# A change to a kernel

A Trainium2 kernel in raw Bass. Each change is traced through the code before it is run; then its result is given, and at the end why.

## The inputs

From the reference program:

~~~python
D_MODEL = 1024
BATCH = 1
SEQ = 256
DEPTH = 2
N_HEADS_A = 8
HEAD_DIM_A = 64
KV_LATENT = 256
IDX_HEADS = 8
IDX_DIM = 64
TOPK_MAX = 256
Q_BLOCK = 128
SSM_D_INNER = 1024
SSM_HEADS = 16
SSM_HEAD_DIM = SSM_D_INNER // SSM_HEADS
SSM_GROUPS = 2
SSM_STATE = 128
SSM_CONV = 4
SSM_CHUNK = 128
SC_WIDTH = D_MODEL
SC_CONV = 3
D_FF = -(-8 * D_MODEL // (3 * 256)) * 256
EPS = 1e-6
A_SIZES = (N_HEADS_A * HEAD_DIM_A, KV_LATENT, IDX_HEADS * IDX_DIM, IDX_DIM, IDX_HEADS)
B_SIZES = (SSM_D_INNER, SSM_D_INNER + 2 * SSM_GROUPS * SSM_STATE, SSM_HEADS)
D_IN_EVEN = sum(A_SIZES) + sum(B_SIZES)
D_OUT_EVEN = N_HEADS_A * HEAD_DIM_A + SSM_D_INNER
DEPTH_2 = 1
HEAD_DIM = 64
FOX_HEADS = 8
SWA_HEADS = 8
SWA_KV_HEADS = 2
SWA_GROUP = SWA_HEADS // SWA_KV_HEADS
WINDOW = 128
ROPE_THETA = 10000.0
N_GROUPS = 8
EXPERTS_PER_GROUP = 8
N_EXPERTS = N_GROUPS * EXPERTS_PER_GROUP
TOP_K = 2
D_EXPERT = D_MODEL // 2
MOE_BLOCK = 128
FOX_W = FOX_HEADS * HEAD_DIM
N_IN = sum(IN_SPLITS)
def setup_inputs(seed=0):
    out = dict(first_inputs(seed))
    for name, value in second_inputs(seed + 1).items():
        if name != "x":
            out[name + "_2"] = value
    return out
def setup_inputs(seed=0):
    import zlib
    import numpy as np
    out = dict(_drawn_inputs(seed))
    spreads = {}
    factors = {'l0_kv_norm': 5.283,
     'l1_ffn_norm': 3.944,
     'b_gate_2': 8.0,
     'attn_sinks_2': 5.156,
     'b_group_2': 8.0,
     'b_expert_2': 7.894,
     'l0_conv_b': 2.671,
     'l0_ssm_norm': 3.369}
    for name, (base, spread) in spreads.items():
        noise = np.random.default_rng([zlib.crc32(name.encode()), seed]).standard_normal(out[name].shape)
        drawn = base * np.exp(spread * noise) if base else spread * noise
        out[name] = __import__('jax').numpy.asarray(drawn.astype(out[name].dtype))
    for name, factor in factors.items():
        out[name] = (out[name] * factor).astype(out[name].dtype)
    return out
~~~

## The kernel

This version passes the check below. Parts that the changes do not touch are left out, as marked.

~~~python
from contextlib import ExitStack
import numpy as np
import concourse.bass as bass
from concourse import mybir
F32 = mybir.dt.float32
F32R = mybir.dt.float32r
I32 = mybir.dt.int32
ALU = mybir.AluOpType
ACT = mybir.ActivationFunctionType
AX_X = mybir.AxisListType.X
P = 128
T = 256
NT = T // P
D = 1024
KD = D // P
# ... lines 16 to 34 left out
CAP = 64
SLOTS = 6
SLOT = 4096
X_SLOTS = 10
# ... lines 39 to 63 left out
class PsumOrder:
    def __init__(self, tile_ready, act_drained, dve_drained):
        self.tile_ready = tile_ready
        self.sem = {"act": act_drained, "dve": dve_drained}
# ... lines 68 to 73 left out
        bank = self.cursor % 8
# ... lines 75 to 79 left out
        assert name not in self.info, name
# ... lines 81 to 88 left out
        for name, before in pairs:
# ... lines 90 to 101 left out
    def emptied_as(self, *names):
        counts = sorted(self.info[name][2] for name in names)
# ... lines 104 to 107 left out
    def bank(self, name):
        return self.place[name][0]
    def ready(self, name):
        return self.tile_ready, self.info[name][1]
# ... lines 112 to 115 left out
        before = self.place[name][1]
        if before is None or before not in self.info:
# ... lines 118 to 124 left out
        self.last = [None] * SLOTS
        self.unit = {}
    def add(self, name, n_dma, release, slot=None):
        if slot is None:
            slot, self.next = self.next % SLOTS, self.next + 1
        before = self.last[slot]
        self.dmas[slot] += n_dma
        self.unit[name] = (slot, before, 16 * self.dmas[slot])
        self.last[slot] = release
# ... lines 134 to 145 left out
    def add(self, name, words, release, at=None):
# ... lines 147 to 158 left out
        last = {}
# ... lines 160 to 165 left out
        self.eng, self.sem, self.base = eng, sem, 0
# ... lines 167 to 172 left out
        self.groups, self.experts = registers["groups"], registers["experts"]
        self.units, self.sent, self.halves_out, self.late, self.landings = (
            registers.get(name) for name in ("units", "sent", "halves_out", "late", "landings"))
def program(nc, d, out):
    with ExitStack() as ctx:
        def sb(name, shape, dt=F32):
            return ctx.enter_context(nc.sbuf_tensor(name, shape, dt))
        def sem(name):
            return ctx.enter_context(nc.semaphore(name))
        small = sb("small", [P, N_SMALL])
        pos = sb("pos", [P, NT], I32)
        passes_i = sb("passes_i", [P, 1], I32)
# ... lines 185 to 188 left out
        with ExitStack() as float32_names:
            ring, xn, xnT, arena = [float32_names.enter_context(nc.sbuf_tensor(name, shape, F32)) for name, shape in (
# ... lines 191 to 212 left out
        def c(name, a=None, b=None):
            at, width = AT[name]
            a, b = (0, width) if a is None else (a, a + 1 if b is None else b)
            return small[:, at + a:at + b]
        ident, tri, strict, ones = c("ident"), c("tri"), c("strict"), c("ones")
# ... lines 218 to 250 left out
        sp = few(7, NT * 16)
# ... lines 252 to 256 left out
        XN_LO = {0: xn_r, 1: xn_r, 2: xn_lo_f, 3: xn_r, 4: xn_r}
# ... lines 258 to 284 left out
        sel_g = carve(NT, P)
# ... lines 286 to 288 left out
        SPARE = arena_at[0]
        SPARE_WORDS = 6 * D_EXPERT
# ... lines 291 to 293 left out
        X_FIRST = SPARE + SPARE_WORDS
        assert X_FIRST + 2 * SLOT <= squares_at
        assert squares_at <= ARENA - 2 * SLOT
        X_ARENA = (ARENA - SLOT, X_FIRST, X_FIRST + SLOT, ARENA - 2 * SLOT)
        spare_tail = part(xnT[:, :, :].rearrange("p k t -> p (k t)"), KD * CAP, (SLOT - SPARE_WORDS,))
        xg = part(xnT[:, :, :].rearrange("p k t -> p (k t)"), 0, (KD, CAP))
# ... lines 300 to 303 left out
        g_eq, g_first, g_hot_9 = few(NT, 8), few(NT), few(NT, 9)
        g_hot = g_hot_9[:, :, 0:8]
# ... lines 306 to 309 left out
        gate8, rank8, rank = few(NT, 8), few(NT, 8), few(NT)
        most, passes_f = few(1), few(1)
        last_ss, last_m = few(NT, 2), few(NT)
        gate_s = few(PER_GROUP)
        psum = ctx.enter_context(nc.psum_tensor("psum", [P, 8, 512], F32))
# ... lines 315 to 321 left out
        x_landed = [sem(f"x_landed{i}") for i in range(X_SLOTS - SLOTS)]
# ... lines 323 to 348 left out
        x_final, scaled_ready = sem("x_final"), sem("scaled_ready")
        y_gated = sem("y_gated")
        r_sub, r_exp, r_gate, r_pass = sem("r_sub"), sem("r_exp"), sem("r_gate"), sem("r_pass")
# ... lines 352 to 357 stand in the diff
        out_ready, out_sent = sem("out_ready"), sem("out_sent")
        m_y_half, m_first_part = sem("m_y_half"), sem("m_first_part")
        late_landed = [sem(f"late_landed{i}") for i in range(5)]
        x_gained, out_scaled = sem("x_gained"), sem("out_scaled")
        O = PsumOrder(tile_ready, act_drained, dve_drained)
# ... lines 363 to 367 left out
        def logit_tiles(pair):
# ... lines 369 to 490 left out
        W = WeightRing(landed)
        S = SplitOrder(W, w_high, w_low)
        for n, last, width, at in (("misc", "ik", N_MISC, HIGH_IN), ("iq", "iq1", 512, None), ("q", "q1", 512, None),
                                   ("xb0", "xb1", 512, HIGH_IN), ("kv", "v1", 0, None), ("xb1", "xb3", 512, None),
                                   ("xb2", "xb5", 512, HIGH_IN), ("z0", "z10", 512, None),
                                   ("z1", "z11", 512, None)):
# ... lines 497 to 510 left out
        def plan_ffn_weights(n):
            for j in range(NF):
                first = W.next
# ... lines 514 to 525 left out
        for i, (n, last, width) in enumerate((("fq", "fq1", 512), ("fk", "fk1", 512), ("fv", "fv1", 512),
                                              ("misc2", "misc2_1", 264), ("sq", "sq1", 512), ("gf0", "gf1", 512),
                                              ("gf1", "gf3", 512), ("gs0", "gs1", 512), ("gs1", "gs3", 512))):
# ... lines 529 to 534 left out
        MOE = [("w1", 0), ("w3", 0)]
# ... lines 536 to 538 left out
        NM = len(MOE)
# ... lines 540 to 545 left out
        FIRST = W.next
        X_PLACE = [X_ARENA[0]] + [-1 - (FIRST + i) % SLOTS for i in range(4)] + [X_ARENA[1], X_ARENA[2]] + [
            -1 - (FIRST + i) % SLOTS for i in (4, 5)] + [X_ARENA[3]]
        assert len(X_PLACE) == X_SLOTS
        FFN1_DONE, FOX_BRANCH, SWA_BRANCH, FIRST_ROWS, LAST_ROWS = (
            O.ready("ffn1_11"), W.last[FIRST % SLOTS], W.last[(FIRST + 2) % SLOTS], W.last[(FIRST + 4) % SLOTS], O.ready("out2_11"))
        assert W.last[(FIRST + 5) % SLOTS] == LAST_ROWS and W.last[(FIRST + 3) % SLOTS] == SWA_BRANCH
        X_FREE = [FFN1_DONE, FOX_BRANCH, FOX_BRANCH, SWA_BRANCH, SWA_BRANCH, SWA_BRANCH, SWA_BRANCH, FIRST_ROWS, LAST_ROWS, LAST_ROWS]
# ... lines 554 to 559 left out
        TRANSFERS, LAST_TRANSFERS = [("w13", 0)], []
# ... lines 561 to 566 left out
        LAST_TRANSFERS = [m for m in TRANSFERS if m not in LAST_TRANSFERS] + LAST_TRANSFERS
# ... lines 568 to 586 left out
        PARTS, Q = 4, SLOT // 4
        SPARE_UNIT = X_SLOTS
        FIRST_BUFFER = [u if u <= X_SLOTS else (u - X_SLOTS - 1) % X_SLOTS for u in range(NM)]
        IN_PARTS = [(X_SLOTS + 1, X_SLOTS + 2), (X_SLOTS + 3, X_SLOTS + 4)]
        PIECES = {ND - 2: [(0, SLOT), (SLOT, TWO)],
                  ND - 1: [(0, 2 * Q), (2 * Q, 4 * Q), (4 * Q, 6 * Q), (6 * Q, 7 * Q), (7 * Q, 8 * Q)]}
        LATE = {late: n for n, late in enumerate((i, w0) for i in PIECES for w0, _ in PIECES[i] if w0)}
        def hidden_T(final, e):
            return hT_late[:, e - FIRST_LATE, :, :] if final and e >= FIRST_LATE else hT[:, e % 2, :, :]
        def x_words(i, a, b):
            if i == SPARE_UNIT:
# ... lines 598 to 606 stand in the diff
            if i == SPARE_UNIT:
                return spare_landed, 0
            at = X_PLACE[i]
            if at < 0:
# ... lines 611 to 618 stand in the diff
            return psum[:, O.bank(name), :]
        def bank2(name, w=T):
            return bank(name)[:, 0:2 * w].rearrange("p (a b) -> p a b", a=2)
# ... lines 622 to 632 left out
        NORMS = {0: 0, 1: 1, 2: 2, 3: 3, "first": 4, 4: 5, 5: 6, "last": 7}
        GAIN = ["attn_norm", "ffn_norm", "l1_norm", "ffn1_norm", "attn2_norm", "moe_norm"]
        def gain(n, k):
            return gain4[:, k:k + 1] if n == 4 else c(GAIN[n], k)
        KINDS = {"mla": 0, "fox": 1, "swa": 2}
        NU = len(UNITS)
        H_BANK, Y_BANK, T_BANK, SMALL_BANK, XG_BANK, S_BANK = (0, 1), (4, 5), 6, 7, 3, (2, 3, 7, 4)
        def hi_lo_passes(x_hi, x_lo, u_hi, u_lo):
            return ((x_hi, u_hi), (x_hi, u_lo), (x_lo, u_hi))
        @block.sync
        def _(sp):
            sp.dma_start(small[:, 0:N_FIRST], d["small"][:, 0:N_FIRST]).then_inc(small_in, 16)
            for tc in range(NT):
# ... lines 646 to 656 left out
            def ffn(n, w):
                for j in range(FFN_RING):
                    load(f"ffn{n}_{j}", (ring[:, FFN_SLOT[n][j], 0:FFN_WORDS], w[j]))
                with sp.Fori(1, NF // FFN_RING) as i:
                    for b in range(FFN_RING):
                        sp.wait_ge(ffn_part, i * FFN_RING + (n * (NF - 1) + b - FFN_RING + 1))
                        sp.dma_start(ring[:, FFN_SLOT[n][b], 0:FFN_WORDS],
                                     w[bass.ds(i * FFN_RING + b, 1)].rearrange("a p n -> p (a n)")).then_inc(landed[FFN_SLOT[n][b]], 16)
# ... lines 665 to 688 left out
            sp.dma_start(norm_row[:, :], d["final_norm"].to_broadcast([P, D])).then_inc(row_in, 16)
# ... lines 690 to 699 left out
            def part_load(u, a, b):
                i = FIRST_BUFFER[u]
                sp.dma_start(x_words(i, a, b), weight_rows(MOE[u], a, b)).then_inc(x_sem(i)[0], 16)
            def double_load(i, double, group):
# ... lines 704 to 707 left out
                if isinstance(group, int):
                    w = d[kind][group * count + n]
                else:
                    w = d[kind][bass.ds(group[kind] + n, 1)].rearrange("a p n -> p (a n)")
                sp.dma_start(words, w).then_inc(landing, 16)
            def spare_load():
                for a, b in ((0, SPARE_WORDS), (SPARE_WORDS, SLOT)):
                    part_load(SPARE_UNIT, a, b)
            sp.wait_ge(*X_FREE[0])
            part_load(0, 0, SLOT)
            load("pf", (ring[:, W.slot("pf"), :], d["proj"][0]))
            load("ps", (ring[:, W.slot("ps"), :], d["proj"][1]))
# ... lines 720 to 726 stand in the diff
            spare_load()
            sp.wait_ge(r_pass, 1)
            passes = sp.value_load(passes_i[0:1, 0:1], min_val=1, max_val=T // CAP)
            with sp.Fori(0, passes) as p:
                units, parts = sp.snap(p * PASS), sp.snap(p * (len(IN_PARTS) * (PARTS - 1)))
                for pair, released in enumerate(IN_PARTS):
                    for i in range(PARTS):
                        if i < PARTS - 1:
                            sp.wait_ge(m_first_part, parts + (pair * (PARTS - 1) + i + 1))
                        else:
                            sp.wait_ge(m_unit, units + (2 * pair + 2))
# ... lines 738 to 757 left out
                for i in range(KEEP, ND):
# ... lines 759 to 761 left out
                    else:
                        _, pair = LAST_TRANSFERS[i]
                        words, rows = DOUBLE_WORDS[i % KEEP], d["w2"][(N_GROUPS - 1) * (PER_GROUP // 2) + pair]
                        for w0, w1 in PIECES[i]:
                            landing = late_landed[LATE[i, w0]] if w0 else x_sem(DOUBLES[i % KEEP][0])[0]
                            sp.dma_start(words[:, w0:w1], rows[:, w0:w1]).then_inc(landing, 16)
# ... lines 768 to 774 stand in the diff
            sp.dma_start(norm_row[:, :], d["final_norm2"].to_broadcast([P, D])).then_inc(row_in, 16)
            for tc in range(NT):
                sp.wait_ge(out_ready, tc + 1)
# ... lines 778 to 781 left out
        def _(pe):
# ... lines 783 to 787 left out
            def end(name, ins):
                seen[0] += 1
                assert O.ready(name)[1] == seen[0], name
                ins.then_inc(tile_ready, 1)
# ... lines 792 to 818 left out
            def halves(unit):
# ... lines 820 to 828 left out
            def project_pair(dst, n_norm, u, columns_of):
                first = hi_lo_passes(xnT_r, XN_LO[n_norm], *u)
                pe.wait_ge(x_high, 4 * n_norm + 1)
                for i, (a, w) in enumerate(first):
                    if i == 2:
                        pe.wait_ge(f_low, n_norm * KD + 1)
                    for m in range(2):
                        at = columns_of(0, m)
                        mm(dst[:, m * T:(m + 1) * T], w[:, at:at + P], a[:, 0, :], start=(i == 0 and m == 0), stop=False,
                           skip_group_check=True)
# ... lines 839 to 960 left out
            def ffn(n, before):
# ... lines 962 to 968 left out
                def gate_up_row(b, slot, m, k):
                    u_hi, u_lo = unit(b, slot)
                    at = (m * KD + k) * P
                    mm(gu[b % 2][m], u_hi[:, at:at + P], both_halves[:, :, k, :], start=(k == 0), stop=(k == KD - 1),
                       skip_group_check=True)
                    return mm(gu[b % 2][m][:, 1, :], u_lo[:, at:at + P], xnT_r[:, k, :], start=False, stop=(k == KD - 1),
                              skip_group_check=True)
# ... lines 976 to 995 left out
                for m in range(2):
                    row = slice(m * KD * P, m * KD * P + P)
# ... lines 998 to 1000 left out
                for m in range(2):
                    row = slice(m * KD * P, m * KD * P + P)
                    mm(gu[0][m][:, 1, :], u_hi[:, row], XN_LO[2 * n + 1][:, 0, :], start=False, stop=False,
                       skip_group_check=True)
# ... lines 1005 to 1313 left out
            def branch_half(n, j, m):
                name, first = f"{n}{j}", 0 if n == "pf" else 4
# ... lines 1316 to 1333 left out
            pe.wait_ge(*O.drained("swa_o5"))
# ... lines 1335 to 1337 left out
            def occupy(n):
                for _ in range(n):
                    mm(bank("idle").rearrange("p (a b) -> p a b", a=4), ident, ident.unsqueeze(1).to_broadcast([P, 4, P]),
                       start=True, stop=True)
# ... lines 1342 to 1386 left out
            route(1, 1)
            occupy(2)
# ... lines 1389 to 1398 stand in the diff
                else:
                    double, _ = double_of(final, unit)
# ... lines 1401 to 1404 left out
            def unit_words(first, final, unit, a, b):
                if first:
                    return x_words(FIRST_BUFFER[MOE.index(unit)], a, b)
                double, at = double_of(final, unit)
                return DOUBLE_WORDS[double % KEEP][:, at + a:at + b]
            def gate_and_up(was, first, final, e, between):
                pe.wait_ge(*unit_landed(was, first, final, ("w1", e)))
                if first:
                    pe.wait_ge(*unit_landed(was, first, final, ("w3", e)))
# ... lines 1414 to 1433 left out
            def expert_out(was, first, final, e, between):
                pe.wait_ge(*unit_landed(was, first, final, ("w2", e)))
# ... lines 1436 to 1438 left out
                for h in range(2):
                    if h == 1:
                        between()
                    for j in range(NE):
                        if final and e == E7 and h == 1 and j == NE // 2:
                            send_last(was, 0)
                        side, word = j % 2 * CAP, (h * NE + j) * 512
                        double, at = double_of(final, ("w2", e))
                        late = LATE.get((double, at + word)) if final else None
                        if late is not None:
                            pe.wait_ge(late_landed[late], was.late + 16)
                        last = mm(psum[side:side + CAP, Y_BANK[h], :], hidden_T(final, e)[:, j, :],
                                  unit_words(first, final, ("w2", e), word, word + 512),
                                  start=(e == 0 and j < 2), stop=(e == E7 and j >= NE - 2), skip_group_check=True)
# ... lines 1453 to 1464 stand in the diff
                    last = mm(psum[:, SMALL_BANK, 0:PER_GROUP], sel_g[:, tc, :], gate8[:, tc, :],
                              start=(tc == 0), stop=(tc == NT - 1))
                last.then_inc(m_gate_mm, 1)
            def turn_selection(was):
                pe.wait_ge(m_gate, was.groups + 1)
                pe.wait_ge(m_scd, was.sent + 2)
                for tc in range(NT):
                    last = nc.tensor.transpose(psum[:, SMALL_BANK, tc * P:(tc + 1) * P], sel_g[:, tc, :], ident)
# ... lines 1473 to 1481 left out
            def residual_in_bank(i):
                tc, h = RES[i]
                mm(psum[:, LAST_BANK[i], :], ident, x[:, tc, h * 512:(h + 1) * 512], start=True, stop=False,
                   skip_group_check=True)
            def send_last(was, h):
                for part_y, ready in ((y_hi, (m_y_hi, was.halves_out + (h + 1))),
                                      (y_lo, (m_y_lo, was.halves_out + (h + 2)))):
                    pe.wait_ge(*ready)
                    for tc in range(NT):
                        last = mm(psum[:, LAST_BANK[2 * tc + h], :], sel_gT[:, tc * P:(tc + 1) * P],
                                  part_y[:, h * 512:(h + 1) * 512], start=False, stop=(part_y is y_lo),
                                  skip_group_check=True)
                        if part_y is y_lo:
# ... lines 1495 to 1517 stand in the diff
                        if final and e == E7:
                            turn_hidden(was, E7 - 1)
                            residual_in_bank(2)
                            residual_in_bank(3)
                            turned = nothing
                        gate_and_up(was, first, final, e, turned)
                    if kind == "w2":
                        turned = (lambda: turn_hidden(was, E7)) if e == E7 - 1 and not final else nothing
                        expert_out(was, first, final, e, turned)
                    if (kind, e) == ("w3", 0) and not first:
                        send_back(was)
                    if (kind, e) == ("w3", 1):
                        turn_selection(was)
                    if (kind, e) == ("w2", E7 - 1) and not final:
                        pe.wait_ge(m_selT, was.groups + 1)
                        gather(was.groups + 2)
                        gates_of()
                    if kind == "w2" and e in (0, 1) and final:
                        pe.wait_ge(m_selT, was.groups + 1)
                        residual_in_bank(e)
# ... lines 1538 to 1552 stand in the diff
            def square(n, source, dump=(xn[:, 0, :], xn[:, 1, :])):
                for tc in range(NT):
                    act.wait_ge(*source(tc))
# ... lines 1556 to 1572 left out
            def split(name):
# ... lines 1574 to 1577 left out
                A(hi, ring[:, W.slot(name), 0:hi.shape[-1]], ACT.Copy).then_inc(w_high, 1)
# ... lines 1579 to 1609 left out
            def ffn(n, before, after):
# ... lines 1611 to 1615 left out
                with act.Fori(0, NF // FFN_RING) as i:
                    for b in range(FFN_RING):
                        nxt, slot = b + 2, FFN_SLOT[n][(b + 2) % FFN_RING]
                        act.wait_ge(landed[slot], i * 16 + W.landed(f"ffn{n}_{nxt}")[1])
                        A(arena_r[:, FFN_HIGH[n][nxt % FFN_RING]:][:, 0:FFN_WORDS], ring[:, slot, 0:FFN_WORDS],
                          ACT.Copy).then_inc(w_high, 1)
# ... lines 1622 to 1628 left out
            for i, at in enumerate(MISC_PART):
                act.wait_ge(*((misc_in[i], 16) if i < 3 else W.landed("misc")))
                A(high_half("misc")[:, at], ring[:, W.slot("misc"), at],
                  ACT.Copy).then_inc(misc_high if i < 3 else w_high, 1)
            norm_T_hi(0)
            for i, at in enumerate(IQ_HALF):
                act.wait_ge(*((iq_in, 16) if i == 0 else W.landed("iq")))
                A(high_half("iq")[:, at], ring[:, W.slot("iq"), at], ACT.Copy).then_inc(iq_high if i == 0 else w_high, 1)
# ... lines 1637 to 1666 left out
            for j in range(6):
# ... lines 1668 to 1670 left out
                A(xp[:, j % 2, :, 3:259], bank2(f"xb{j}"), ACT.Copy).then_inc(act_drained, 1)
# ... lines 1672 to 1793 left out
            act.wait_ge(*O.ready("swa_o5"))
            split("out2w1")
            def square_row(n, tc):
                act.wait_ge(*O.drained(f"out2_{tc}1"))
                A(xn[:, tc, :], x[:, tc, :], ACT.Square, accum_out=ss[:, NORMS[n], tc:tc + 1]).then_inc(squares, 1)
            square_row(5, 0)
            for tc, h in RES[:3]:
                name = f"norm5_{tc}{h}"
                act.wait_ge(*O.ready(name))
                A(xnT[:, 4 * h:4 * h + 4, tc * P:(tc + 1) * P], bank(name).rearrange("p (k t) -> p k t", k=4),
                  ACT.Copy).then_inc(act_drained, 1)
# ... lines 1805 to 1809 left out
            act.wait_ge(r_pass, 1)
            passes = act.value_load(passes_i[0:1, 0:1], min_val=1, max_val=T // CAP)
            def gathered(ready):
                act.wait_ge(m_xg, ready)
                A(xg[:, :, :], psum[:, XG_BANK, :].rearrange("p (k c) -> p k c", k=KD), ACT.Copy).then_inc(m_xg_ready, 1)
            def selection(ready):
                act.wait_ge(m_sel_turned, ready)
                A(sel_gT, psum[:, SMALL_BANK, 0:T], ACT.Copy).then_inc(m_selT, 1)
            def hidden_raw(was, at, e):
                if e == 0:
                    act.wait_ge(m_gate, was.groups + 1)
                act.wait_ge(m_unit, was.units + (at + 1))
                A(h_raw[:, e % 2, :], psum[:, H_BANK[e % 2], :], ACT.Copy, scale=gate_s[:, e:e + 1]).then_inc(m_raw, 1)
            def hidden_silu(was, e):
                act.wait_ge(m_turned, was.experts + (e + 1))
                A(act_e[:, :, :], psum[:, T_BANK, :].rearrange("p (a b) -> p a b", a=NE)[:, :, 0:CAP], ACT.Silu).then_inc(m_silu, 1)
            def result_hi(i):
                A(y_hi[:, i * 512:(i + 1) * 512], psum[:, Y_BANK[i], :], ACT.Copy).then_inc(m_y_hi, 1)
            def counts(p, g):
                n = act.snap(p * N_GROUPS + g)
                return Counts(groups=n, experts=act.snap(n * PER_GROUP), units=act.snap(n * NM))
            def group(was, final):
                for at, (kind, e) in enumerate(LAST_MOE if final else MOE):
                    if kind == "w3":
                        if e > 0:
                            hidden_silu(was, e - 1)
                        hidden_raw(was, at, e)
                    if (kind, e) == ("w3", 1):
                        selection(was.groups + 1)
                hidden_silu(was, E7)
                if not final:
                    gathered(was.groups + 2)
                act.wait_ge(m_y_half, was.groups + 1)
                result_hi(0)
                act.wait_ge(m_unit, was.units + NM)
                result_hi(1)
            with act.Fori(0, passes) as p:
                group(counts(p, 0), False)
                with act.Fori(1, N_GROUPS - 1) as g:
                    group(counts(p, g), False)
# ... lines 1850 to 1856 stand in the diff
                A(xn[:, tc, h * 512:(h + 1) * 512], psum[:, LAST_BANK[2 * tc + h], :], ACT.Square,
                  accum_out=last_ss[:, tc, h:h + 1]).then_inc(squares, 1)
            for tc in range(NT):
                act.wait_ge(x_gained, tc + 1)
                act.wait_ge(rstd_ready, NT * NORMS["last"] + tc + 1)
                A(x[:, tc, 0:512], h_raw[:, tc, :], ACT.Copy, scale=rstd[:, NORMS["last"], tc:tc + 1]).then_inc(out_scaled, 1)
        @block.vector
        def _(dve):
            V = nc.vector
            step = Steps(dve, dve_step)
            def drain(name, ins):
                ins.then_inc(dve_drained, 1)
                dve.wait_ge(*O.drained(name))
# ... lines 1870 to 1908 left out
            def scaled_norm(n, done, row):
                dve.wait_ge(row_in, row)
# ... lines 1911 to 1915 left out
            def add_out(name):
                for tc, h in RES:
# ... lines 1918 to 1920 left out
                    drain(tile, V.tensor_tensor(part_x, part_x, bank(tile), ALU.add))
            def copy(name, dst, width=512):
# ... lines 1923 to 1926 left out
                drain(name, V.tensor_copy(dst, src))
# ... lines 1928 to 1940 left out
            def attention(kinds, mask_of, dst_of, others=(), tiles=(), between=()):
                def masked(kind, u):
# ... lines 1943 to 1946 left out
                    if kind == "fox":
# ... lines 1948 to 1952 left out
                        drain(name, last)
# ... lines 1954 to 1959 left out
                    drain(name, V.scalar_tensor_tensor(dst_l, bank(name).rearrange("p (a b) -> p a b", a=nh), DH ** -0.5,
# ... lines 1961 to 1978 left out
                def mixed(kind, u):
# ... lines 1980 to 1986 left out
                    drain(name, V.tensor_tensor(lo, src, hi.bitcast(F32), ALU.subtract))
# ... lines 1988 to 2001 left out
            def ffn(n, after):
# ... lines 2003 to 2005 left out
                def hidden(i, b, rows_read=None):
# ... lines 2007 to 2009 left out
                    V.tensor_reduce(gate_n[:, b, :], gate.rearrange("p i t -> p t i"), AX_X, ALU.add).then_inc(gate_summed, 1)
                    dve.wait_ge(gate_summed, j)
                    V.tensor_tensor(gate_n[:, b, :], gate_n[:, b, :], ffn_root, ALU.mult).then_inc(ffn_scaled, 1)
                    V.tensor_reduce(h_f[:, b, :], up.rearrange("p i t -> p t i"), AX_X, ALU.add).then_inc(up_summed, 1)
# ... lines 2014 to 2203 left out
            for j in range(KD):
# ... lines 2205 to 2212 left out
                drain(name, V.tensor_tensor(cv[:, b, 2:T + 2], c_sb[:, b, :], bank(name)[:, T:2 * T], ALU.mult))
# ... lines 2214 to 2219 left out
                drain(f"b{j}", V.tensor_tensor(sc_conv[:, b, :], sc_conv[:, b, :], bank(f"b{j}")[:, 0:T], ALU.mult))
# ... lines 2221 to 2233 left out
            V.tensor_tensor(root12, rstd[:, NORMS["first"], :], rstd[:, NORMS[4], :], ALU.mult).then_inc(root12_ready, 1)
            split("fv")
            copy("root4", root4, T)
            def scaled_pair(name, dst):
                dve.wait_ge(*O.ready(name))
                drain(name, V.tensor_tensor(dst, bank2(name), over_features(root4), ALU.mult))
# ... lines 2240 to 2252 left out
            V.tensor_scalar(cosr[:, :, :], cosr[:, :, :], -1.0, float(np.pi / 2), ALU.mult, ALU.add).then_inc(angles, 1)
# ... lines 2254 to 2275 left out
            drain("fox_c", V.tensor_copy(fox_c[:, :, :], bank("fox_c")[:, 0:16].rearrange("p (a b) -> p a b", a=NT)))
# ... lines 2277 to 2279 left out
            def fox_gated(j):
# ... lines 2281 to 2283 left out
                drain(f"pf{j}", V.tensor_tensor(gated, bank2(f"pf{j}"), gated, ALU.mult))
# ... lines 2285 to 2300 left out
            for j in range(4):
# ... lines 2302 to 2305 left out
                drain(f"ps{j}", V.tensor_tensor(both, bank2(f"ps{j}"), gates[:, 1, chunks, :], ALU.mult))
# ... lines 2307 to 2311 left out
            def added(tc, h):
# ... lines 2313 to 2315 left out
                drain(tile, V.tensor_tensor(part_x, part_x, bank(tile), ALU.add))
            def row(tc):
                dve.wait_ge(rstd_ready, NT * NORMS[5] + tc + 1)
                V.scalar_tensor_tensor(xn[:, tc, :], x[:, tc, :], rstd[:, NORMS[5], tc:tc + 1], norm_row[:, :],
                                       ALU.mult, ALU.mult).then_inc(x_rows, 1)
            def logits(tc):
# ... lines 2322 to 2324 left out
                drain(name, V.scalar_tensor_tensor(r_log[:, tc, :], bank(name)[:, 0:72], rstd[:, NORMS[5], tc:tc + 1],
# ... lines 2326 to 2328 left out
            dve.wait_ge(row_in, 32)
            row(0)
            added(1, 1)
# ... lines 2332 to 2338 stand in the diff
            def first_max(v, eq, first, m, hot):
                step(V.tensor_reduce(m, v, AX_X, ALU.max))
                step(V.tensor_tensor(eq[:, :, :], v, per_token(m, 8), ALU.is_equal))
                step(V.tensor_tensor(eq[:, :, :], eq[:, :, :], c("down8").unsqueeze(1).to_broadcast([P, NT, 8]), ALU.mult))
                step(V.tensor_reduce(first, eq[:, :, :], AX_X, ALU.max))
                step(V.tensor_tensor(hot[:, :, :], eq[:, :, :], per_token(first, 8), ALU.is_equal))
            g_log = r_log[:, :, 0:8]
            first_max(g_log, g_eq, g_first, g_max, g_hot)
            V.tensor_tensor(g_exp[:, :, :], g_log, per_token(g_max, 8), ALU.subtract).then_inc(r_sub, 1)
            V.engine_nop().then_inc(r_gate, 1)
# ... lines 2349 to 2354 stand in the diff
                                g_hot[:, tc, :].unsqueeze(2).to_broadcast([P, 8, 8]), ALU.mult).then_inc(e_masked, 1)
            for tc in range(NT):
# ... lines 2357 to 2378 stand in the diff
            V.tensor_tensor(e_d, e_m2, e_m1, ALU.subtract).then_inc(r_sub, 1)
            def gates_in_place(ready):
# ... lines 2381 to 2388 stand in the diff
            dve.wait_ge(r_exp, 2)
            step(V.tensor_scalar(e_den, e_x, 1.0, None, ALU.add))
            step(V.reciprocal(e_den, e_den))
# ... lines 2392 to 2396 left out
            dve.wait_ge(r_pass, 1)
            passes = dve.value_load(passes_i[0:1, 0:1], min_val=1, max_val=T // CAP)
            def add_back(count):
                for i, (tc, h) in enumerate(RES):
                    dve.wait_ge(m_sc, count.sent + (i + 1))
                    part_x = x[:, tc, h * 512:(h + 1) * 512]
                    V.tensor_tensor(part_x, part_x, psum[:, S_BANK[i], :], ALU.add).then_inc(m_scd, 1)
# ... lines 2404 to 2407 left out
            def result_lo(count, i):
                at = slice(i * 512, (i + 1) * 512)
                dve.wait_ge(m_y_hi, count.halves_out + (i + 1))
                V.tensor_tensor(y_lo[:, at], psum[:, Y_BANK[i], :], y_hi[:, at].bitcast(F32), ALU.subtract).then_inc(m_y_lo, 1)
            def counts(p, g):
                n = dve.snap(p * N_GROUPS + g)
                return Counts(groups=n, experts=dve.snap(n * PER_GROUP), sent=dve.snap(n * 4), halves_out=dve.snap(n * 2))
            def group(count, g, first, final):
                if first:
                    gates_in_place(count.groups + 1)
                else:
                    add_back(count)
                hidden(count, 0, final)
                dve.wait_ge(m_sel_turned, count.groups + 1)
                if final:
                    V.tensor_scalar(rank, rank, float(CAP), None, ALU.subtract).then_inc(scaled_ready, 1)
                    dve.wait_ge(scaled_ready, p + (1 + NT))
                else:
                    select(g + 1)
                for e in range(1, PER_GROUP):
                    hidden(count, e, final)
                if not final:
                    gates_in_place(count.groups + 2)
                for i in range(2):
                    result_lo(count, i)
            with dve.Fori(0, passes) as p:
                count = counts(p, 0)
                with dve.If(p > 0):
                    dve.wait_ge(m_sc, count.sent + 4)
                    for i, (tc, h) in enumerate(RES):
                        V.tensor_copy(x[:, tc, h * 512:(h + 1) * 512], psum[:, LAST_BANK[i], :]).then_inc(m_scd, 1)
                    dve.wait_ge(m_sel_turned, count.groups)
# ... lines 2440 to 2446 left out
            for tc in range(NT):
                dve.wait_ge(squares, NT * last + tc + 1)
                V.tensor_tensor(h_raw[:, tc, :], psum[:, LAST_BANK[2 * tc], :], norm_row[:, 0:512], ALU.mult).then_inc(x_gained, 1)
# ... lines 2450 to 2454 left out
        def _(pool):
            G = nc.gpsimd
            step = Steps(pool, pool_step)
            def inverse_root(total_, mean_, out_, size, done):
                step(G.tensor_scalar(mean_, total_, 1.0 / size, EPS, ALU.mult, ALU.add))
                G.tensor_tensor(out_, mean_, c("half", 0), ALU.pow).then_inc(done, 1)
# ... lines 2461 to 2492 left out
            def decayed(i):
# ... lines 2494 to 2501 left out
                G.tensor_tensor(pT[:, i % 2, :].rearrange("p (a b) -> p a b", a=4),
                                pr[:, i % 2, :].rearrange("p (a b) -> p a b", a=4),
                                cbT[:, 2 * cc + hq // 2, :].unsqueeze(1).to_broadcast([P, 4, P]), ALU.mult).then_inc(ssm_w, 1)
# ... lines 2505 to 2554 left out
                G.tensor_tensor(rstd[:, r, tc:tc + 1], mean[:, r, tc:tc + 1], c("half", 0), ALU.pow).then_inc(rstd_ready, 1)
# ... lines 2556 to 2597 left out
    for name, (at, width) in AT.items():
# ... lines 2599 to 2640 left out
~~~

## The check

Each version is built for the chip and then run in the instruction-level simulator with its race detector on. The run must end, and the outputs must be finite and agree with the reference within bounds. A version can fail by a data race, a semaphore race, a deadlock, NaN or inf, wrong values, a read of memory that it has not written, or a refusal by the build. The simulator fills memory that was never written with NaN and refuses most reads of bytes that still belong to an earlier tile.

## Change 1, to the kernel above

~~~diff
--- before.py
+++ after.py
@@ -352,6 +352,7 @@
         e_masked = sem("e_masked")
         x_rows, m_sel, m_xg, m_xg_ready = sem("x_rows"), sem("m_sel"), sem("m_xg"), sem("m_xg_ready")
         m_gate_mm, m_sel_turned, m_selT, m_gate = sem("m_gate_mm"), sem("m_sel_turned"), sem("m_selT"), sem("m_gate")
+        first_gathered, first_rows = sem("first_gathered"), sem("first_rows")
         m_unit, m_silu, m_h = sem("m_unit"), sem("m_silu"), sem("m_h")
         m_raw, m_turned = sem("m_raw"), sem("m_turned")
         m_y_hi, m_y_lo, m_sc, m_scd = sem("m_y_hi"), sem("m_y_lo"), sem("m_sc"), sem("m_scd")
@@ -598,9 +599,12 @@
                 return arena[:, SPARE + a:SPARE + b] if b <= SPARE_WORDS else spare_tail[:, a - SPARE_WORDS:b - SPARE_WORDS]
             at = X_PLACE[i]
             return ring[:, -1 - at, a:b] if at < 0 else arena[:, at + a:at + b]
+        def first_pieces(u):
+            if any(u in pair for pair in IN_PARTS):
+                return PARTS
+            return 3 if u in (5, 6) else 2 if u == SPARE_UNIT else 1
         def first_dmas(i):
-            return sum((PARTS if any(u in pair for pair in IN_PARTS) else 2 if u == SPARE_UNIT else 1)
-                       for u in range(NM) if FIRST_BUFFER[u] == i)
+            return sum(first_pieces(u) for u in range(NM) if FIRST_BUFFER[u] == i)
         def x_dmas(i):
             return first_dmas(i) + (ND // KEEP * (N_GROUPS - 1) if i in [head for head, _ in DOUBLES] else 0)
         def x_sem(i):
@@ -611,8 +615,7 @@
                 return landed[-1 - at], 16 * W.dmas[-1 - at]
             return x_landed[X_ARENA.index(at)], 0
         def first_landed(at):
-            return sum((PARTS if any(u in pair for pair in IN_PARTS) else 2 if u == SPARE_UNIT else 1)
-                       for u in range(at + 1) if FIRST_BUFFER[u] == FIRST_BUFFER[at])
+            return sum(first_pieces(u) for u in range(at + 1) if FIRST_BUFFER[u] == FIRST_BUFFER[at])
         LAST_BANK = (2, 3, 7, 0)
         BY_HALF = [(tc, h) for h in range(2) for tc in range(NT)]
         def bank(name):
@@ -720,7 +723,21 @@
             rows("out2", d["out_w2"], 2)
             sp.wait_ge(x_final, NT)
             sp.dma_start(norm_row[:, :], d["moe_norm"].to_broadcast([P, D])).then_inc(row_in, 16)
-            for u in range(1, X_SLOTS):
+            assert X_PLACE[5] == X_FIRST and X_PLACE[6] == X_FIRST + SLOT and X_FREE[5] == X_FREE[6] == SWA_BRANCH
+            sp.wait_ge(*O.ready("swa_o5"))
+            part_load(5, 3 * Q, 4 * Q)
+            part_load(6, 0, Q)
+            sp.wait_ge(*FOX_BRANCH)
+            part_load(1, 0, SLOT)
+            part_load(2, 0, SLOT)
+            part_load(5, 0, Q)
+            part_load(6, Q, 2 * Q)
+            sp.wait_ge(*SWA_BRANCH)
+            part_load(3, 0, SLOT)
+            part_load(4, 0, SLOT)
+            part_load(5, Q, 3 * Q)
+            part_load(6, 2 * Q, 4 * Q)
+            for u in range(7, X_SLOTS):
                 sp.wait_ge(*X_FREE[u])
                 part_load(u, 0, SLOT)
             sp.wait_ge(*O.ready("router1"))
@@ -768,7 +785,9 @@
                 with sp.If(p + 1 < passes):
                     sp.wait_ge(m_unit, units + PASS)
                     for u in range(X_SLOTS):
-                        part_load(u, 0, SLOT)
+                        cuts = {5: (0, Q, 3 * Q, 4 * Q), 6: (0, Q, 2 * Q, 4 * Q)}.get(u, (0, SLOT))
+                        for a, b in zip(cuts, cuts[1:]):
+                            part_load(u, a, b)
                     sp.wait_ge(m_sc, sp.snap(p * (4 * N_GROUPS)) + (4 * N_GROUPS + 4))
                     spare_load()
             sp.wait_ge(x_rows, NT)
@@ -1389,10 +1408,10 @@
             pe.wait_ge(r_gate, 1)
             begin("rank")
             mm(bank("rank")[:, 0:8], strict, g_hot[:, 0, :], start=True, stop=True)
-            mm(bank("rank")[:, 8:16], ones, g_hot[:, 0, :], start=True, stop=False)
-            mm(bank("rank")[:, 8:16], strict, g_hot[:, 1, :], start=False, stop=True)
-            mm(bank("rank")[:, 16:24], ones, g_hot[:, 0, :], start=True, stop=False)
-            end("rank", mm(bank("rank")[:, 16:24], ones, g_hot[:, 1, :], start=False, stop=True))
+            mm(bank("rank")[:, 8:24].rearrange("p (a b) -> p a b", a=2), ones, g_hot[:, 0, :].unsqueeze(1).to_broadcast([P, 2, 8]),
+               start=True, stop=False, skip_group_check=True)
+            mm(bank("rank")[:, 16:24], ones, g_hot[:, 1, :], start=False, stop=True, skip_group_check=True)
+            end("rank", mm(bank("rank")[:, 8:16], strict, g_hot[:, 1, :], start=False, stop=True, skip_group_check=True))
             def unit_landed(was, first, final, unit):
                 if first:
                     i, landed_by = FIRST_BUFFER[MOE.index(unit)], first_landed(MOE.index(unit))
@@ -1453,12 +1472,14 @@
                     if e == E7 and h == 0:
                         last.then_inc(m_y_half, 1)
                 last.then_inc(m_unit, 1)
-            def gather(ready):
+            def gather(ready, halves=False):
                 pe.wait_ge(m_sel, ready)
                 for k in range(KD):
                     for tc in range(NT):
                         last = mm(psum[:, XG_BANK, k * CAP:(k + 1) * CAP], xn[:, tc, k * P:(k + 1) * P], sel_g[:, tc, 0:CAP],
                                   start=(tc == 0), stop=(tc == NT - 1))
+                    if halves and k == KD // 2 - 1:
+                        last.then_inc(first_gathered, 1)
                 last.then_inc(m_xg, 1)
             def gates_of():
                 for tc in range(NT):
@@ -1495,23 +1516,26 @@
                             last.then_inc(m_sc, 1)
             occupy(1)
             pe.wait_ge(x_rows, NT)
-            gather(1)
+            gather(1, True)
             pe.wait_ge(r_pass, 1)
             passes = pe.value_load(passes_i[0:1, 0:1], min_val=1, max_val=T // CAP)
-            occupy(1)
             sizes = sorted({x_dmas(i) for i in range(X_SLOTS + 1)})
             def counts(p, g, since_first):
                 n = pe.snap(p * N_GROUPS + g)
                 return Counts(groups=n, experts=pe.snap(n * PER_GROUP), sent=pe.snap(n * 4), halves_out=pe.snap(n * 2),
                               late=pe.snap(p * 16),
                               landings={k: pe.snap(p * (16 * k) + since_first * (16 * ND // KEEP)) for k in sizes})
-            def group(was, first, final):
+            def group(was, first, final, p):
                 def nothing():
                     pass
                 def first_gates():
+                    pe.wait_ge(m_xg_ready, was.groups + 1)
                     pe.wait_ge(r_gate, 2)
                     gates_of()
-                pe.wait_ge(m_xg_ready, was.groups + 1)
+                if first:
+                    pe.wait_ge(first_rows, p + 1)
+                else:
+                    pe.wait_ge(m_xg_ready, was.groups + 1)
                 for kind, e in LAST_MOE if final else MOE:
                     if kind == "w3":
                         turned = (lambda: turn_hidden(was, e - 1)) if e > 0 else first_gates if first else nothing
@@ -1538,15 +1562,15 @@
                     if (kind, e) == ("w2", FIRST_LATE) and final:
                         turn_hidden(was, E7)
             with pe.Fori(0, passes) as p:
-                group(counts(p, 0, 0), True, False)
+                group(counts(p, 0, 0), True, False, p)
                 with pe.Fori(1, N_GROUPS - 1) as g:
-                    group(counts(p, g, g - 1), False, False)
+                    group(counts(p, g, g - 1), False, False, p)
                 was = counts(p, N_GROUPS - 1, N_GROUPS - 2)
-                group(was, False, True)
+                group(was, False, True, p)
                 send_last(was, 1)
                 with pe.If(p + 1 < passes):
                     pe.wait_ge(m_scd, was.sent + 6)
-                    gather(was.groups + 2)
+                    gather(was.groups + 2, True)
         @block.scalar
         def _(act):
             A = nc.scalar.activation
@@ -1850,7 +1874,13 @@
                 was = counts(p, N_GROUPS - 1)
                 group(was, True)
                 with act.If(p + 1 < passes):
-                    gathered(was.groups + 2)
+                    half = KD // 2
+                    act.wait_ge(first_gathered, p + 2)
+                    A(xg[:, 0:half, :], psum[:, XG_BANK, 0:half * CAP].rearrange("p (k c) -> p k c", k=half),
+                      ACT.Copy).then_inc(first_rows, 1)
+                    act.wait_ge(m_xg, was.groups + 2)
+                    A(xg[:, half:KD, :], psum[:, XG_BANK, half * CAP:KD * CAP].rearrange("p (k c) -> p k c", k=half),
+                      ACT.Copy).then_inc(m_xg_ready, 1)
             n = act.snap(passes * (4 * N_GROUPS))
             for i, (tc, h) in enumerate(BY_HALF):
                 act.wait_ge(m_sc, n + (i + 1))
@@ -2332,7 +2362,6 @@
             dve.wait_ge(*O.ready("norm5_11"))
             drain("norm5_11", V.tensor_copy(xnT[:, 4:8, P:2 * P], bank("norm5_11").rearrange("p (k t) -> p k t", k=4)))
             logits(0)
-            row(1)
             logits(1)
             def per_token(v, n):
                 return v.unsqueeze(2).to_broadcast([P, NT, n])
@@ -2349,6 +2378,23 @@
             V.engine_nop().then_inc(m_scd, 2)
             V.engine_nop().then_inc(m_y_lo, 1)
             V.engine_nop().then_inc(m_sc, 4)
+            row(1)
+            dve.wait_ge(*O.ready("rank"))
+            step(V.tensor_tensor(rank8[:, :, :], bank("rank")[:, 0:16].rearrange("p (a b) -> p a b", a=NT), g_hot[:, :, :],
+                                 ALU.mult))
+            step(V.tensor_reduce(rank, rank8[:, :, :], AX_X, ALU.add))
+            def select(group):
+                for tc in range(NT):
+                    last = V.tensor_scalar(sel_g[:, tc, :].rearrange("p (a b) -> p a b", a=2),
+                                           c("iota").unsqueeze(1).to_broadcast([P, 2, CAP]), rank[:, tc:tc + 1],
+                                           g_hot_9[:, tc, bass.ds(group, 1)], ALU.is_equal, ALU.mult)
+                last.then_inc(m_sel, 1)
+            select(0)
+            drain("rank", V.tensor_reduce(most, bank("rank")[:, 16:24], AX_X, ALU.max))
+            step(V.tensor_scalar(passes_f, most, float(CAP), 1.0, ALU.is_gt, ALU.add))
+            for full in range(2, T // CAP):
+                step(V.scalar_tensor_tensor(passes_f, most, float(full * CAP), passes_f, ALU.is_gt, ALU.add))
+            V.tensor_copy(passes_i[:, :], passes_f).then_inc(r_pass, 1)
             for tc in range(NT):
                 e8 = e_all[:, tc, :].rearrange("p (g e) -> p g e", g=8)
                 V.tensor_tensor(e8, r_log[:, tc, 8:72].rearrange("p (g e) -> p g e", g=8),
@@ -2357,22 +2403,6 @@
                 dve.wait_ge(e_masked, tc + 1)
                 last = V.tensor_reduce(e_sel[:, tc, :], e_all[:, tc, :].rearrange("p (g e) -> p e g", g=8), AX_X, ALU.add)
             step(last)
-            dve.wait_ge(*O.ready("rank"))
-            step(V.tensor_tensor(rank8[:, :, :], bank("rank")[:, 0:16].rearrange("p (a b) -> p a b", a=NT), g_hot[:, :, :],
-                                 ALU.mult))
-            drain("rank", V.tensor_reduce(most, bank("rank")[:, 16:24], AX_X, ALU.max))
-            step(V.tensor_reduce(rank, rank8[:, :, :], AX_X, ALU.add))
-            def select(group):
-                for tc in range(NT):
-                    last = V.tensor_scalar(sel_g[:, tc, :].rearrange("p (a b) -> p a b", a=2),
-                                           c("iota").unsqueeze(1).to_broadcast([P, 2, CAP]), rank[:, tc:tc + 1],
-                                           g_hot_9[:, tc, bass.ds(group, 1)], ALU.is_equal, ALU.mult)
-                last.then_inc(m_sel, 1)
-            select(0)
-            step(V.tensor_scalar(passes_f, most, float(CAP), 1.0, ALU.is_gt, ALU.add))
-            for full in range(2, T // CAP):
-                step(V.scalar_tensor_tensor(passes_f, most, float(full * CAP), passes_f, ALU.is_gt, ALU.add))
-            V.tensor_copy(passes_i[:, :], passes_f).then_inc(r_pass, 1)
             first_max(e_sel[:, :, :], e_eq1, e_f1, e_m1, e_hot1)
             step(V.scalar_tensor_tensor(e_rest[:, :, :], e_hot1[:, :, :], NEG, e_sel[:, :, :], ALU.mult, ALU.add))
             first_max(e_rest[:, :, :], e_eq2, e_f2, e_m2, e_hot2)
@@ -2381,8 +2411,11 @@
                 dve.wait_ge(m_gate_mm, ready)
                 V.scalar_tensor_tensor(gate_s[:, :], psum[:, SMALL_BANK, 0:PER_GROUP], c("gated"), c("lone"), ALU.mult,
                                        ALU.add).then_inc(m_gate, 1)
+            half = KD // 2
+            dve.wait_ge(first_gathered, 1)
+            V.tensor_copy(xg[:, 0:half, :], psum[:, XG_BANK, 0:half * CAP].rearrange("p (k c) -> p k c", k=half)).then_inc(first_rows, 1)
             dve.wait_ge(m_xg, 1)
-            V.tensor_copy(xg[:, :, :], psum[:, XG_BANK, :].rearrange("p (k c) -> p k c", k=KD)).then_inc(m_xg_ready, 1)
+            V.tensor_copy(xg[:, half:KD, :], psum[:, XG_BANK, half * CAP:KD * CAP].rearrange("p (k c) -> p k c", k=half)).then_inc(m_xg_ready, 1)
             dve.wait_ge(r_exp, 1)
             step(V.tensor_reduce(g_sum, g_exp[:, :, :], AX_X, ALU.add))
             step(V.reciprocal(g_w, g_sum))
~~~

### Trace

1. The diff, in order.
 - New semaphores `first_gathered` and `first_rows`.
 - `first_pieces(u)` gives 3 DMAs to units 5 and 6; `first_dmas` and `first_landed` use it.
 - SP loads units 1 to 6 in a new order, with units 5 and 6 in three pieces; the reload for later passes uses the same number of pieces.
 - The `rank` matmuls merge into one broadcast write of columns 8:24 plus two accumulations.
 - `gather(ready, halves)` raises `first_gathered` after k = 3, on XG_BANK = 3.
 - PE `group` takes `p`, waits on `first_rows` and moves the `m_xg_ready` wait into `first_gates`; one `occupy(1)` goes.
 - ACT copies xg in two halves between passes.
 - DVE moves `row(1)`, the rank work, `select(0)` and `passes_i` earlier, and copies the first xg in two halves.

2. DMA counts. Unit 5 gets 3Q:4Q, 0:Q and Q:3Q, which together make 0:4Q. Unit 6 gets 0:Q, Q:2Q and 2Q:4Q. The reload cuts (0,Q,3Q,4Q) and (0,Q,2Q,4Q) also give three each. `first_landed(5)` is 3, so a full wait needs 48 on `x_landed[1]`. Pieces in flight share that semaphore, but per the Trainium skill's DMA page only a full count proves landing, and the wait is for all three. `x_dmas` and `sizes` follow `first_dmas`. This closes.

3. Can the pieces land early on live bytes? The first two target X_FIRST+3Q to X_FIRST+5Q after `O.ready("swa_o5")`, where SWA_BRANCH stood before. The arena layout and the home of the split halves are left out, so the old readers cannot be listed. Units 1 to 4 keep their `X_FREE` conditions. No fault is shown.

4. Rank. Columns 0:8 are written by `strict` with start. The 8:24 write with start=True clears the bank's written bits but not the data of 0:8, then sets the bits of 8:24. Later, 16:24 adds `ones*g_hot1`, and 8:16 adds `strict*g_hot1`, both with start=False onto set bits. The sums equal the old ones. The operand `[P,2,8]` with step 0 has the same form as the one in `occupy`. `end("rank", ...)` sits on the last matmul. Correct.

5. DVE order. `row(1)` still waits for `rstd_ready`, and `x_rows` still reaches NT before PE gathers. `rank8` and `rank` are each stepped before `select(0)`; `most` is drained before `passes_f`. No other drain lies between `logits(1)` and `drain("rank", ...)` in either version, so the drain counts keep their order. `step(last)` still precedes `first_max(e_sel...)`. This closes.

6. Counts of the new semaphores. Pass 0: PE raises `first_gathered` to 1, DVE waits for 1 and raises `first_rows` to 1, and PE waits for p+1 = 1. At the end of pass 0 with a second pass, `gather(..., True)` makes it 2; ACT waits for p+2 = 2 and raises `first_rows` to 2; pass 1 waits for 2. A middle pass p = 2 waits for 3, and ACT raised it under p = 1 after waiting for 3. In the last pass the `If` is skipped on PE and ACT alike. The ACT increment cannot precede the DVE one, because the first pass must finish first. No semaphore race and no cycle appear. DVE makes both xg copies before it waits for anything that the first group produces.

7. Is xg complete before PE reads k = 4..7? `first_rows` covers only 0:4. The rest depends on `first_gates`, called through `between` in `gate_and_up`, whose loop is left out. Where it is called cannot be read. The last earlier readers of xnT are PE instructions before the gather, so the xg writes themselves are ordered after them.

8. The half gather. PE code:
 `last = mm(psum[:, XG_BANK, k * CAP:(k + 1) * CAP], ...)`, then at k = 3 `last.then_inc(first_gathered, 1)`, then k = 4..7 with no wait. With CAP = 64, k = 0..3 fill columns 0:256 and k = 4..7 fill 256:512. 512 fp32 are 2 KiB, so both halves lie in bank 3, on all 128 partitions.
 DVE code: `dve.wait_ge(first_gathered, 1)`, then `V.tensor_copy(xg[:, 0:half, :], psum[:, XG_BANK, 0:half * CAP]...)`. Nothing orders this read with the eight matmuls of k = 4..7. `m_xg` is waited for only afterwards.

9. Do disjoint columns excuse it? The Trainium skill's PSUM page says a TensorE write and a VectorE or ScalarE access to the same bank and quadrant collide even at disjoint columns, and asks for guarding by bank. So the old full wait on `m_xg` protected more than the bytes. Could DVE be late enough by chance? Between `select(0)` and the copy, DVE runs the passes steps, the expert masks and two `first_max` calls, so the gather may already be done in pass 0. That is timing, not ordering: after k = 3 no PE instruction waits for DVE, and DVE waits for nothing later than `first_gathered`.

10. The same for later passes: ACT waits for `first_gathered, p + 2` and reads bank 3 columns 0:256 while PE goes on to k = 4. ACT has finished `result_hi(1)` and has no other work, whereas PE's gather still waits for `m_scd`, so the overlap would be direct there. It requires passes > 1, i.e. some group with more than 64 tokens; the inputs shown do not settle that.

11. Does the rest of the kernel keep to banks? `m_y_half` releases Y_BANK[0] = 4 while PE moves to bank 5; H_BANK alternates between 0 and 1; `turn_selection` waits for `m_gate` before reusing bank 7. The printed handoffs give away a whole bank at a time. The new split of bank 3 is the exception.

12. The other shared banks. The moved `m_xg_ready` wait still precedes `gates_of` in bank 7. `first_rows` comes after DVE's rank drain, so banks 0 and 1 are no less ordered than before. The removed `occupy(1)` carries no semaphore.

13. Weighing. DMA counts, rank sums, order on DVE and semaphore counts hold. Steps 3 and 7 rest on lines left out and count as no fault. The fault found is the first-half copy from bank 3 beside PE's writes of the second half, unordered in pass 0 and again between passes. The forecast is a PSUM bank conflict, reported as a data race. The doubt is whether the detector treats disjoint columns of one bank as a conflict, or only accesses that overlap in time, which pass 0 may avoid.

Verdict before the run: it fails with a data race (chance of passing: 36 in 100).

### Result

The version failed with a data race.

~~~text
PsumBankConflict: PSUM bank conflict (core 0): DVE READ(psum) and the earlier PE WRITE(psum) both use PSUM bank 3, partitions 0-31, and nothing orders them: the earlier instruction is PE instruction #4944 and engine DVE is only synchronized with PE instructions through #4936.
Prior Instruction I-5115 :  PE Matmult out=[dt.float32@psum_set+1984:[[4096, 128], [1, 64]]] in=[dt.float32@arena_set+128:[[22016, 128], [1, 64]], dt.float32@xn_set+1920:[[2048, 128], [1, 128]]] start_tensor_calc=False stop_tensor_calc=True tile_size=(128, 128) tile_position=(0, 0)  update:S[m_xg]++1
Current Instruction I-8810 : DVE TensorCopy wait:S[first_gathered]>=1 out=[dt.float32@xnT_set:[[2048, 128], [1, 256]]] in=[dt.float32@psum_set+1536:[[4096, 128], [1, 256]]]  update:S[first_rows]++1
~~~

## Trying a fix

Step 8 found this: DVE's copy waiting for `first_gathered` reads bank 3, words 1536 to 1791, while I-5115, the last k = 7 matmul, writes word 1984. PE #4936 is the last ordered instruction, #4944 the conflicting one. The second half needs its own bank.

~~~diff
--- before.py
+++ after.py
@@ -1477,5 +1477,6 @@
                 for k in range(KD):
                     for tc in range(NT):
-                        last = mm(psum[:, XG_BANK, k * CAP:(k + 1) * CAP], xn[:, tc, k * P:(k + 1) * P], sel_g[:, tc, 0:CAP],
+                        xg_bank = S_BANK[0] if halves and k >= KD // 2 else XG_BANK
+                        last = mm(psum[:, xg_bank, k * CAP:(k + 1) * CAP], xn[:, tc, k * P:(k + 1) * P], sel_g[:, tc, 0:CAP],
                                   start=(tc == 0), stop=(tc == NT - 1))
                     if halves and k == KD // 2 - 1:
@@ -1880,5 +1881,5 @@
                       ACT.Copy).then_inc(first_rows, 1)
                     act.wait_ge(m_xg, was.groups + 2)
-                    A(xg[:, half:KD, :], psum[:, XG_BANK, half * CAP:KD * CAP].rearrange("p (k c) -> p k c", k=half),
+                    A(xg[:, half:KD, :], psum[:, S_BANK[0], half * CAP:KD * CAP].rearrange("p (k c) -> p k c", k=half),
                       ACT.Copy).then_inc(m_xg_ready, 1)
             n = act.snap(passes * (4 * N_GROUPS))
@@ -2390,6 +2391,6 @@
                                            g_hot_9[:, tc, bass.ds(group, 1)], ALU.is_equal, ALU.mult)
                 last.then_inc(m_sel, 1)
+            drain("rank", V.tensor_reduce(most, bank("rank")[:, 16:24], AX_X, ALU.max))
             select(0)
-            drain("rank", V.tensor_reduce(most, bank("rank")[:, 16:24], AX_X, ALU.max))
             step(V.tensor_scalar(passes_f, most, float(CAP), 1.0, ALU.is_gt, ALU.add))
             for full in range(2, T // CAP):
@@ -2416,5 +2417,5 @@
             V.tensor_copy(xg[:, 0:half, :], psum[:, XG_BANK, 0:half * CAP].rearrange("p (k c) -> p k c", k=half)).then_inc(first_rows, 1)
             dve.wait_ge(m_xg, 1)
-            V.tensor_copy(xg[:, half:KD, :], psum[:, XG_BANK, half * CAP:KD * CAP].rearrange("p (k c) -> p k c", k=half)).then_inc(m_xg_ready, 1)
+            V.tensor_copy(xg[:, half:KD, :], psum[:, S_BANK[0], half * CAP:KD * CAP].rearrange("p (k c) -> p k c", k=half)).then_inc(m_xg_ready, 1)
             dve.wait_ge(r_exp, 1)
             step(V.tensor_reduce(g_sum, g_exp[:, :, :], AX_X, ALU.add))
~~~

Bank 2 takes k = 4..7, so the first copy shares no bank with them. Between passes, `m_scd` at `was.sent + 6` covers all four `LAST_BANK` copies; `send_back` follows `m_xg_ready`. The rank drain now precedes `select(0)`, so `rank`, whose bank is not printed, is empty before the gather. Remaining risks: an older reader of bank 2, the left-out place of `between`, and the early weight pieces. A pass is likelier than not. Chance of passing: 77 in 100.

The patched version passed the check.

The run confirms that the unordered pair in bank 3 is gone; the patched version was not run on a chip. Separate banks cure the fault, and the first-half copy still needs no `m_xg`. By the code, the ACT copy between passes is mended too; the text does not show whether the run made a second pass. Draining `rank` before `select(0)` guards against a bank fixed in left-out lines: no run tested it alone, and it gives up that part of the change's earlier selection.

## Why change 1 failed

The rule comes from the message and the Trainium skill's PSUM page: guard by bank and quadrant, not by address. A chip can raise `PSUM_COLLISION` and read wrong data if the two accesses overlap in time; that overlap was not run. Before the change, `dve.wait_ge(m_xg, 1)` stood ahead of the whole copy, and `gathered` did the same for ACT between passes.

The trace in hindsight. Step 8 decided it, and step 9 supplied the rule for disjoint columns. Step 1 misplaces one move: the diff puts `row(1)` later, from before `logits(1)` to after the `engine_nop` calls; the rank work, `select(0)` and `passes_i` do move earlier. The conclusion does not rest on it. Step 9 has one false clause: "after k = 3 no PE instruction waits for DVE". PE later executes `pe.wait_ge(r_pass, 1)` and waits on `first_rows`, both raised by DVE in the first pass. They stand after all eight remaining matmuls, so they order none of them before the copy, and the conclusion holds.

Steps 3, 7 and 12 rest partly on left-out lines: the arena's earlier readers, the place of `between`, and the banks behind `O`. The result settles step 13's doubt: the checker objects to disjoint columns when nothing orders the pair. Step 10's ACT copy between passes has the same unordered pair, not named by the message.

To carry over. When a PSUM handoff is split so that a reader starts on the first columns while TensorE still writes later ones, check whether both parts share a bank and quadrant; disjoint columns do not separate them, so use different banks or quadrants, or keep the wait on the last matmul. The same check applies to any two different engines that access PSUM, two reads included.
